# A change to a kernel

A Trainium2 kernel in raw Bass for eight cores. Each change is traced through the code before it is run; then its result is given, and at the end why.

## The inputs

From the reference program:

~~~python
D_MODEL = 2048
BATCH = 4
SEQ = 2048
DEPTH = 1
DEC_BATCH = 128
DEC_SEQ = 4
PAST_LEN = 16384
PAGE_SIZE = 128
MEM_LEN = 256
EPS = 1e-6
CONV_WIDTH = 3
D_CONV = D_MODEL // 2
D_GLA = D_MODEL - D_CONV
GLA_HEADS = 4
GLA_DV = D_GLA // GLA_HEADS
GLA_DK = GLA_DV // 2
GLA_RANK = 16
GLA_TAU = 16.0
GLA_CHUNK = 64
X_HEADS = 4
X_HD = D_MODEL // X_HEADS
D_FF = 5632
SIZES_IN = (D_CONV, D_CONV, D_CONV, GLA_HEADS * GLA_DK, GLA_HEADS * GLA_DK,
            GLA_HEADS * GLA_DV, GLA_HEADS * GLA_DV, GLA_RANK)
N_IN = sum(SIZES_IN)
kernel_name = "hymba_conv_gla_memxattn_convffn_step"
def setup_inputs(seed: int = 0) -> dict:
    key = jax.random.key(seed)
    ks = iter(jax.random.split(key, 40))
    def nrm(shape, scale):
        return jax.random.normal(next(ks), shape, jnp.float32) * scale
    def gain(shape):
        return 1.0 + nrm(shape, 0.02)
    L = DEPTH
    return {
        "x_prompt": nrm((BATCH, SEQ, D_MODEL), 1.0),
        "x_sample": nrm((DEC_BATCH, DEC_SEQ, D_MODEL), 1.0),
        "mem_prompt": nrm((BATCH, MEM_LEN, D_MODEL), 1.0),
        "cache_conv": nrm((L, DEC_BATCH, CONV_WIDTH - 1, D_CONV), 0.5),
        "state_gla": nrm((L, DEC_BATCH, GLA_HEADS, GLA_DK, GLA_DV), 0.3),
        "cache_ffn": nrm((L, DEC_BATCH, CONV_WIDTH - 1, D_FF), 1.0),
        "cache_mem_k": nrm((L, DEC_BATCH, MEM_LEN, X_HEADS, X_HD), 1.0),
        "cache_mem_v": nrm((L, DEC_BATCH, MEM_LEN, X_HEADS, X_HD), 1.0),
        "norm_mix": gain((L, D_MODEL)),
        "w_in": nrm((L, D_MODEL, N_IN), D_MODEL ** -0.5),
        "conv_w": nrm((L, CONV_WIDTH, D_CONV), CONV_WIDTH ** -0.5),
        "w_gate2": nrm((L, GLA_RANK, GLA_HEADS * GLA_DK), GLA_RANK ** -0.5),
        "b_gate": nrm((L, GLA_HEADS * GLA_DK), 0.1),
        "gla_norm": gain((L, D_GLA)),
        "w_out": nrm((L, D_MODEL, D_MODEL), D_MODEL ** -0.5),
        "norm_x": gain((L, D_MODEL)),
        "norm_mem": gain((L, D_MODEL)),
        "w_xq": nrm((L, D_MODEL, D_MODEL), D_MODEL ** -0.5),
        "w_xk": nrm((L, D_MODEL, D_MODEL), D_MODEL ** -0.5),
        "w_xv": nrm((L, D_MODEL, D_MODEL), D_MODEL ** -0.5),
        "w_xo": nrm((L, D_MODEL, D_MODEL), D_MODEL ** -0.5),
        "norm_ffn": gain((L, D_MODEL)),
        "w_ffn_gate": nrm((L, D_MODEL, D_FF), D_MODEL ** -0.5),
        "w_ffn_up": nrm((L, D_MODEL, D_FF), D_MODEL ** -0.5),
        "ffn_conv_w": nrm((L, CONV_WIDTH, D_FF), CONV_WIDTH ** -0.5),
        "ffn_conv_b": nrm((L, D_FF), 0.02),
        "w_ffn_down": nrm((L, D_FF, D_MODEL), D_FF ** -0.5),
        "norm_final": gain((D_MODEL,)),
    }
~~~

## The kernel

This version passes the check below. Parts that the changes do not touch are left out, as marked.

~~~python
import numpy as np
from contextlib import ExitStack
import concourse.bass as bass
import concourse.mybir as mybir
from concourse.bass_utils import run_bass_kernel_spmd
F32 = mybir.dt.float32
BF16 = mybir.dt.bfloat16
ALU = mybir.AluOpType
AF = mybir.ActivationFunctionType
AX = mybir.AxisListType
D = 2048
KC = 16
NT = 1092
NP = 1020
C3 = [(0, 364), (364, 728), (728, 1092)]
C3P = [(0, 340), (340, 680), (680, 1020)]
NSEQ = 16
DFF = 5632
FC = 44
EPS = 1e-6
QSC = 128 ** -0.5
XSC = 512 ** -0.5
TILES = [(0, 68)] + [(68 + 128 * i, 128) for i in range(8)]
TILESP = [(128 * i, min(128, NP - 128 * i)) for i in range(8)]
FG = [(0, 4), (4, 12), (12, 20), (20, 28), (28, 36), (36, 44)]
ESZ = {F32: 4, BF16: 2}
G8 = 8
NGR = 229376 // G8
UNIT = 2048
GI = dict(mix=0, x=1, mem=2, ffn=3, fin=4)
CF_AT = {}
CF_N = 0
# ... lines 33 to 35 left out
CB_N = 384 + NT
CLAST = [(0, 448), (448, 896), (896, 1092)]
class Sched:
    def __init__(self, nc, es):
# ... lines 40 to 42 left out
        self.sems = [es.enter_context(nc.semaphore('sem_' + k)) for k in ['pe', 'act', 'dve', 'pool']]
        self.pools = {'w': (4, 20), 's': (20, 52)}
        self.ns = 52
        self.sems += [es.enter_context(nc.semaphore('dsem%d' % i)) for i in range(4, self.ns)]
# ... lines 47 to 56 left out
        free = 1
# ... lines 58 to 82 left out
    def merged(self, aps):
        sp = sorted({s for a in aps if a is not None for s in self.spans(a)})
        out = []
        for l, h in sp:
            if out and l <= out[-1][1] and (l < NGR) == (out[-1][0] < NGR):
                out[-1][1] = max(out[-1][1], h)
            else:
                out.append([l, h])
        return out
    def wait(self, eng, s, v):
        if self.know[eng][s] >= v:
            return
        self.engs[eng].wait_ge(self.sems[s], int(v))
        self.know[eng][s] = v
        i = v // 16 - 1 if s >= 4 else v - 1
        np.maximum(self.know[eng], self.snap[s][i], out=self.know[eng])
# ... lines 99 to 114 left out
        def sn(s):
            v = need[s]
            return self.snap[s][v // 16 - 1 if s >= 4 else v - 1]
# ... lines 118 to 120 left out
    def commit(self, eng, s, v, rs, ws):
        self.snap[s].append(self.know[eng].copy())
        for l, h in ws:
            self.W[:, l:h] = 0
            self.R[:, l:h] = 0
            self.W[s, l:h] = v
        for l, h in rs:
            self.R[s, l:h] = v
    def op(self, eng, fn, r=(), w=()):
        rs, ws = self.merged(r), self.merged(w)
        self.sync(eng, rs, ws)
        s = self.src[eng]
        fn().then_inc(self.sems[s], 1)
        self.val[s] += 1
        self.commit(eng, s, int(self.val[s]), rs, ws)
    def mms(self, items):
        pe = self.nc.tensor
        def fn():
            last = None
            for (o, l, r, st, sp) in items:
                last = pe.matmul(o, lhsT=l, rhs=r, start=st, stop=sp, skip_group_check=True)
            return last
        self.op('pe', fn, r=[x[1] for x in items] + [x[2] for x in items], w=[x[0] for x in items])
    def trs(self, items):
        pe = self.nc.tensor
        def fn():
            last = None
            for (o, i, ident) in items:
                last = pe.transpose(out=o, in_=i, identity=ident)
            return last
        self.op('pe', fn, r=[x[1] for x in items] + [x[2] for x in items], w=[x[0] for x in items])
    def dma(self, eng, out, in_, dst=None, src=None):
        pool = 'w' if eng == 'pool' else 's'
        lo, hi = self.pools[pool]
# ... lines 155 to 163 left out
        self.commit(eng, s, int(self.val[s]), rs, ws)
    def load(self, eng, out, in_):
        self.dma(eng, out, in_, dst=out)
    def store(self, eng, out, in_):
        self.dma(eng, out, in_, src=in_)
    def finish(self):
        for s in range(self.ns):
            if self.val[s] > 0:
                self.wait('sp', s, int(self.val[s]))
class Ring:
    def __init__(self, S, ws, units):
        self.S = S
        self.ws = ws
        self.units = units
        self.q = []
        self.issued = 0
        self.used = 0
        self.head = 0
        self.live = {}
    def add(self, src, *shape):
        self.q.append((src, shape))
    def need(self, i):
        n = 1
        for x in self.q[i][1]:
            n *= x
        return n, -(-n // UNIT)
    def pump(self):
        while self.issued < len(self.q):
# ... lines 192 to 201 left out
            self.issued += 1
    def get(self):
        i = self.used
        self.used += 1
        assert i < self.issued, "no room for a slab"
        n, u = self.need(i)
        at = self.live[i][0]
        shape = self.q[i][1]
        flat = self.ws[:, at * UNIT:at * UNIT + n]
        names = ['a', 'b', 'c'][:len(shape)]
        if len(shape) == 1:
            return i, flat
        return i, flat.rearrange("p (%s) -> p %s" % (' '.join(names), ' '.join(names)), **dict(zip(names, shape)))
    def free(self, i):
        del self.live[i]
        self.pump()
def build():
    nc = bass.Bass("TRN2", target_bir_lowering=False)
    es = ExitStack()
    S = Sched(nc, es)
    pe, act, dve, pool, sp = nc.tensor, nc.scalar, nc.vector, nc.gpsimd, nc.sync
    def din(name, shape):
        return nc.dram_tensor(name, shape, F32, kind="ExternalInput").ap()
    def dout(name, shape):
        return nc.dram_tensor(name, shape, F32, kind="ExternalOutput").ap()
    x_all = din("x_all", [D, NT])
    x_pre = din("x_pre", [D, NP])
# ... lines 229 to 238 left out
    w_k = din("w_k", [4, 128, KC * 128])
    w_q = din("w_q", [4, 128, KC * 128])
    w_v = din("w_v", [4, 128, KC * 256])
# ... lines 242 to 254 left out
    o_mk = dout("o_mk", [D, 256])
    o_mv = dout("o_mv", [256, D])
    o_gla_s = dout("o_gla_s", [NSEQ, 128, 1024])
    B0 = (nc.sbuf_base + 63) // 64 * 64
    TOP = nc.sbuf_usable_end
    OFF = {}
    def at(name, shape, dt, off):
        n = ESZ[dt]
        for x in shape[1:]:
            n *= x
        assert off % 32 == 0 and off + n <= TOP, (name, off, n, TOP)
        t = nc.alloc_sbuf_tensor_at("s_" + name, shape, dt, offset=off)
        S.base[t.name] = ('sb', off)
        OFF[name] = off
        return t
    def r32(x):
        return (x + 31) // 32 * 32
    def stack(off, specs):
        out = {}
        for name, shape, dt in specs:
            out[name] = at(name, shape, dt, off)
            n = ESZ[dt]
            for x in shape[1:]:
                n *= x
            off = r32(off + n)
        return out, off
    def ps(name, shape, bank):
        t = es.enter_context(nc.psum_tensor(name, shape, F32))
        S.base[t.name] = ('ps', bank * 2048)
        return t
    P, off = stack(B0, [("identb", [128, 128], BF16), ("onesb", [128, 128], BF16), ("onesf", [128, 128], F32),
                        ("cf", [128, CF_N], F32), ("stat", [128, 64], F32)])
    RAo = r32(off)
    RBo = RAo + 34944
    RHo = RBo + 34944
    WSo = RHo + 69888
    Xo = WSo + 6 * 4096
    Eo = Xo + 8192
    Zo = Eo + 16384
    RA = at("RA", [128, KC, NT], BF16, RAo)
    RB = at("RB", [128, KC, NT], BF16, RBo)
    RH = at("RH", [128, KC, NT], F32, RHo)
    WS = at("ws", [128, 8 * UNIT], BF16, WSo)
    identb, onesb, onesf, cf, stat = P["identb"], P["onesb"], P["onesf"], P["cf"], P["stat"]
    ring = Ring(S, WS, 6)
    def cfv(name):
        a, n = CF_AT[name]
        return cf[:, a:a + n]
    gains = cfv("gains").rearrange("p (g c) -> p g c", g=5)
    convw = cfv("convw").rearrange("p (k c) -> p k c", k=3)
    fcw = cfv("fcw").rearrange("p (k c) -> p k c", k=3)
# ... lines 306 to 309 left out
    selm = cfv("selm")
    pa = ps("pa", [128, 3, 512], 0)
    pb = ps("pb", [128, 3, 512], 3)
    pc = ps("pc", [128, 512], 6)
    pd = ps("pd", [128, 512], 7)
    SETS = [pa, pb]
    pcb = pc[:].bitcast(BF16)
    pdb = pd[:].bitcast(BF16)
    def v3(pset, w=364, n=128):
        return pset[0:n, :, 0:w]
    def t3(t, c=3):
        return t.rearrange("p (c t) -> p c t", c=c)
    def A_(out, in_, func, scale=None, bias=None, accum=None, extra=()):
        kw = {}
        rd = [in_] + list(extra)
        if scale is not None:
            kw['scale'] = scale
            if not isinstance(scale, float):
                rd.append(scale)
        if bias is not None:
            kw['bias'] = bias
            if not isinstance(bias, float):
                rd.append(bias)
        wr = [out]
        if accum is not None:
            kw['accum_out'] = accum
            wr.append(accum)
        S.op('act', lambda: act.activation(out=out, in_=in_, func=func, **kw), r=rd, w=wr)
    def AC(out, in_):
        S.op('act', lambda: act.copy(out=out, in_=in_), r=[in_], w=[out])
    def TT(out, a, b, op, eng='dve'):
        e = dve if eng == 'dve' else pool
        S.op(eng, lambda: e.tensor_tensor(out=out, in0=a, in1=b, op=op), r=[a, b], w=[out])
    def TS(out, a, s1, op0, s2=None, op1=None, eng='dve'):
        e = dve if eng == 'dve' else pool
        rd = [a] + [x for x in (s1, s2) if x is not None and not isinstance(x, float)]
        kw = dict(scalar1=s1, scalar2=s2, op0=op0)
        if op1 is not None:
            kw['op1'] = op1
        S.op(eng, lambda: e.tensor_scalar(out=out, in0=a, **kw), r=rd, w=[out])
    def STT(out, a, s, b, op0, op1):
        rd = [a, b] + ([] if isinstance(s, float) else [s])
        S.op('dve', lambda: dve.scalar_tensor_tensor(out=out, in0=a, scalar=s, in1=b, op0=op0, op1=op1), r=rd, w=[out])
    def RCP(out, a):
        S.op('dve', lambda: dve.reciprocal(out=out, in_=a), r=[a], w=[out])
    MUL, ADD = ALU.mult, ALU.add
    def unit(pset, wl, xT, ncol=128, nk=KC, order='c', chunks=C3, ks=None):
        ks = list(range(nk)) if ks is None else ks
        if order == 'c':
            for ci, (a, b) in enumerate(chunks):
                S.mms([(pset[0:ncol, ci, 0:b - a], wl(k), xT(k)[:, a:b], k == ks[0], k == ks[-1]) for k in ks])
        else:
            for k in ks:
                unit_k(pset, wl, xT, k, k == ks[0], k == ks[-1], ncol, chunks)
    def unit_k(pset, wl, xT, k, first, last, ncol=128, chunks=C3):
        S.mms([(pset[0:ncol, ci, 0:b - a], wl(k), xT(k)[:, a:b], first, last) for ci, (a, b) in enumerate(chunks)])
    def xa(k):
        return RA[:, k, :]
    def stats(acc, chunks, banks, ln_out, rs_out, rs2_out=None):
        for ci, (a, b) in enumerate(chunks):
            bk = banks[ci % len(banks)]
            S.mms([(bk[:, 0:b - a], onesf[:, :], acc[:, a:b], True, True)])
            A_(ln_out[:, a:b], bk[:, 0:b - a], AF.Ln, scale=1.0 / D, bias=EPS)
        n = chunks[-1][1]
        if rs2_out is not None:
            A_(rs_out[:, 0:n], ln_out[:, 0:n], AF.Exp, scale=-0.5)
            A_(rs2_out[:, 0:n], ln_out[:, 0:n], AF.Exp, scale=-1.0)
        else:
            A_(rs_out[:, 0:n], ln_out[:, 0:n], AF.Exp, scale=-0.5)
    Z, zoff = stack(Zo, [("maskC", [128, 128], BF16), ("mask0", [128, 128], BF16), ("smask", [128, NT], BF16),
                         ("wg2", [16, 512], BF16), ("g1T", [16, NT], BF16), ("g1Tp", [16, NP], BF16),
                         ("expL", [128, 4, 25], F32), ("Sst", [128, 4, 256], F32), ("Sbb", [128, 2, 1024], BF16),
                         ("rcol", [128, 32], F32), ("pcc", [128, 8, 32], F32), ("utl", [128, 8, 34], F32),
                         ("memz", [128, 3, 256], BF16), ("wg1", [128, KC, 16], BF16)])
    maskC, mask0, smask, wg2, g1T, g1Tp = Z["maskC"], Z["mask0"], Z["smask"], Z["wg2"], Z["g1T"], Z["g1Tp"]
    expL, Sst, Sbb_t, rcol, pcc, utl, memz = Z["expL"], Z["Sst"], Z["Sbb"], Z["rcol"], Z["pcc"], Z["utl"], Z["memz"]
    Sbb = [Sbb_t[:, i, :].rearrange("p (h v) -> p h v", h=4) for i in range(2)]
    qt = at("qt", [128, 4, NT], BF16, RHo)
    kt = at("kt", [128, 4, NT], BF16, RHo + 8736)
    vt = at("vt", [128, 9, 1024], BF16, RHo + 17472)
    rstd = at("rstd", [128, NT], F32, RHo + 35904)
    rstd2 = at("rstd2", [128, NT], F32, RHo + 40288)
    R2 = RHo + 44672
    scr = [at("scr%d" % i, [128, NT], F32, R2 + 4384 * i) for i in range(4)]
    rstdp = at("rstdp", [128, NP], F32, R2 + 17536)
    khTp = at("khTp", [128, NP], BF16, R2 + 21632)
    rstdm = at("rstdm", [128, 256], F32, R2 + 23680)
    memt_t = at("memt", [128, 1, 256], BF16, R2 + 24704)
    khp = at("khp", [128, 8, 128], BF16, Xo)
    vp = at("vp", [128, 8, 256], BF16, Xo + 2048)
    ostg = at("ostg", [128, 2, 256], F32, Xo + 6144)
    mema = at("mema", [128, 8, 256], BF16, RHo + 40288)
    memb = at("memb", [128, 4, 256], BF16, RBo + 32640)
    memT = [mema[:, k, :] for k in range(8)] + [memb[:, k, :] for k in range(4)] + [memz[:, k, :] for k in range(3)] + [memt_t[:, 0, :]]
    mkT = at("mkT", [128, KC, 256], BF16, Eo)
    mvb = at("mvb", [128, 2, D], BF16, Eo + 8192)
    xTp = at("xTp", [128, KC, NP], BF16, RBo)
    stg = [at("stg%d" % i, [128, 2, NT], F32, RHo + 8736 * i) for i in range(4)]
    sqs = [at("sqs%d" % i, [128, 2, NT], F32, R2 + 8736 * i) for i in range(2)]
    acc0 = at("acc0", [128, NT], F32, R2 + 17536)
    lnb = at("lnb", [128, NT], F32, RHo + 40288)
    stgp = [at("stgp%d" % i, [128, NP], F32, Eo + 4096 * i) for i in range(4)]
    sqp = [at("sqp%d" % i, [128, NP], F32, Xo + 4096 * i) for i in range(2)]
    memst = at("memst", [128, KC, 256], F32, Eo)
    memsq = at("memsq", [128, 4, 256], F32, Xo)
    with nc.allow_non_contiguous_dma(reason="small constant loads"):
        S.load('sp', cf[:, :], cf_d)
        S.load('pool', identb[:, :], cb_d[:, 0:128])
        S.load('pool', wg2[:, :], wg2_d)
        S.load('pool', maskC[:, :], cb_d[:, 128:256])
        S.load('pool', mask0[:, :], cb_d[:, 256:384])
        S.load('pool', smask[:, :], cb_d[:, 384:384 + NT])
    S.load('pool', Z['wg1'][:, :, :], w_g1.rearrange('p (k n) -> p k n', k=KC))
    S.op('dve', lambda: dve.memset(onesb[:, :], 1.0), w=[onesb[:, :]])
    S.op('dve', lambda: dve.memset(onesf[:, :], 1.0), w=[onesf[:, :]])
    TS(negb, negb, -1.0, MUL)
    wg1 = Z["wg1"]
    NMEM = [3, 3, 3, 3]
    mem_src = [(w_xk, c) for c in range(8)] + [(w_xv, c) for c in range(8)]
    mi = 0
    for h in range(4):
        ring.add(w_k[h], KC, 128)
        ring.add(w_q[h], KC, 128)
        ring.add(w_v[h], KC, 256)
        for _ in range(NMEM[h]):
            ring.add(mem_src[mi][0][mem_src[mi][1]], KC, 256)
            mi += 1
    for j in range(4):
        ring.add(mem_src[mi][0][mem_src[mi][1]], KC, 256)
        ring.add(w_r[j], KC, 256)
        mi += 1
    for j in range(8):
        ring.add(w_conv[j], 3, KC, 128)
    for j in range(8):
        ring.add(w_out[j], KC, 256)
    for j in range(2):
        ring.add(w_xq[j], KC, 256)
    CORD = [list('KKFKKFVVVV')] * 3 + [list('KFKFKFKFVVVV')]
    for h in range(4):
        cnt = dict(K=0, V=0, F=0)
        for o in CORD[h]:
            n = cnt[o]
            cnt[o] += 1
            if o == 'K':
                ring.add(cmk_d[h, n], 16, 256)
            elif o == 'V':
                ring.add(cmv_d[h, n], 8, 512)
            elif h < 3:
                ring.add(w_xq[2 * (h + 1) + n], KC, 256)
            else:
                ring.add(w_xo[0, n], 8, 512)
    for q4 in range(4):
        ring.add(w_xo[1, q4], 8, 512)
    di = 0
    for gi, (f0, f1) in enumerate(FG):
        ng = f1 - f0
        if gi == 0:
            ring.add(w_fgu[f0], 2, KC, 128)
        for c in range(f0 + 1, f1):
            ring.add(w_fgu[c], 2, KC, 128)
        if gi + 1 < len(FG):
            ring.add(w_fgu[f1], 2, KC, 128)
        for q in range(ng // 2):
            ring.add(w_fd[di], ng, 4096 // ng)
            di += 1
    ring.pump()
    x_r = x_all.rearrange("(k p) t -> p k t", p=128)
    for p in range(8):
        st = stg[p % 4]
        sq = sqs[p % 2]
        S.load('sp', st[:, :, :], x_r[:, 2 * p:2 * p + 2, :])
        A_(sq[:, :, :], st[:, :, :], AF.Square)
        A_(RA[:, 2 * p, :], st[:, 0, :], AF.Copy, scale=gains[:, 0, 2 * p:2 * p + 1])
        TS(RA[:, 2 * p + 1, :], st[:, 1, :], gains[:, 0, 2 * p + 1:2 * p + 2], MUL)
        if p == 0:
            TT(acc0[:, :], sq[:, 0, :], sq[:, 1, :], ADD)
        else:
            TT(acc0[:, :], acc0[:, :], sq[:, 0, :], ADD)
            TT(acc0[:, :], acc0[:, :], sq[:, 1, :], ADD)
    ik, wk = ring.get()
    for k in range(KC):
        unit_k(pa, lambda kk: wg1[:, kk, :], xa, k, k == 0, k == KC - 1, ncol=16)
        unit_k(pb, lambda kk: wk[:, kk, :], xa, k, k == 0, k == KC - 1)
    stats(acc0, C3, [pc, pd], lnb, rstd)
    def rcols(row, tiles, c0):
        S.mms([(pd[0:n, i:i + 1], row[0:1, a:a + n], onesf[0:1, 0:1], True, True) for i, (a, n) in enumerate(tiles)])
        for i, (a, n) in enumerate(tiles):
            if n < 128:
                AC(rcol[0:n, c0 + i:c0 + i + 1], pd[0:n, i:i + 1])
        full = [i for i, (a, n) in enumerate(tiles) if n == 128]
        AC(rcol[:, c0 + full[0]:c0 + full[-1] + 1], pd[:, full[0]:full[-1] + 1])
    rcols(rstd, TILES, 0)
    TT(t3(g1T[:, :]), v3(pa, 364, 16), t3(rstd[0:16, :]), MUL)
    def gate(h, gT, chunks, dst, n):
        for ci, (a, b) in enumerate(chunks):
            bank = (pc, pd)[ci % 2]
            S.mms([(bank[:, 0:b - a], wg2[:, h * 128:(h + 1) * 128], gT[:, a:b], True, True)])
            A_(dst[:, a:b], bank[:, 0:b - a], AF.Exp, scale=-1.0, bias=negb[:, h:h + 1])
        A_(dst[:, 0:n], dst[:, 0:n], AF.Ln, scale=1.0, bias=1.0)
    def scan(dst, m, src):
        S.op('dve', lambda: dve.tensor_tensor_scan(out=dst, data0=m, data1=src, initial=0.0, op0=MUL, op1=ADD),
             r=[m, src], w=[dst])
    def gate_main(h):
        gate(h, g1T, C3, scr[0], NT)
        scan(scr[0][:, :], smask[:, :], scr[0][:, :])
        for (e0, c, st_, n) in ((0, 195, 128, 8), (8, 67, 1, 1), (9, 3, 4, 16)):
            A_(expL[:, h, e0:e0 + n], scr[0][:, c:c + st_ * (n - 1) + 1:st_], AF.Exp, scale=-1.0 / 16)
        A_(scr[1][:, :], scr[0][:, :], AF.Exp, scale=1.0 / 16)
        TT(scr[1][:, :], scr[1][:, :], rstd[:, :], MUL)
        A_(scr[2][:, :], scr[0][:, :], AF.Exp, scale=-1.0 / 16)
        TT(scr[2][:, :], scr[2][:, :], rstd[:, :], MUL)
    def gate_pre(h):
        gate(h, g1Tp, C3P, scr[3], NP)
        scan(scr[3][:, 0:NP], onesf[:, 0:1].broadcast_to([128, NP]), scr[3][:, 0:NP])
        nb = stat[:, 0:1]
        TS(nb, scr[3][:, NP - 1:NP], -1.0 / 16, MUL)
        A_(scr[3][:, 0:NP], scr[3][:, 0:NP], AF.Exp, scale=1.0 / 16, bias=nb)
        TT(scr[3][:, 0:NP], scr[3][:, 0:NP], rstdp[:, :], MUL)
    vb = [0]
    def v_tiles(wv, xT, tiles, c0, out):
        for p in range(0, len(tiles), 2):
            bank = (pc, pd)[vb[0] % 2]
            vb[0] += 1
            for i, (a, n) in enumerate(tiles[p:p + 2]):
                S.mms([(bank[0:n, i * 256:(i + 1) * 256], xT[:, k, a:a + n], wv[:, k, :], k == 0, k == KC - 1) for k in range(KC)])
            for i, (a, n) in enumerate(tiles[p:p + 2]):
                A_(out(p + i)[0:n], bank[0:n, i * 256:(i + 1) * 256], AF.Copy, scale=rcol[0:n, c0 + p + i:c0 + p + i + 1])
    mem_n = [0]
    mb = [0]
    def mem_slab():
        c = mem_n[0]
        mem_n[0] += 1
        i, w = ring.get()
        for j in range(2):
            bank = (pc, pd)[mb[0] % 2]
            so = mb[0] % 2
            mb[0] += 1
            if c < 8:
                blk = 2 * c + j
                S.mms([(bank[:, 0:256], w[:, k, j * 128:(j + 1) * 128], memT[k], k == 0, k == KC - 1) for k in range(KC)])
                TT(ostg[:, so, :], bank[:, 0:256], rstdm[:, :], MUL)
                AC(mkT[:, blk, :], ostg[:, so, :])
                S.store('sp', o_mk[blk * 128:(blk + 1) * 128, :], ostg[:, so, :])
            else:
                cc = c - 8
                S.mms([(bank[:, 0:256], memT[k][:, j * 128:(j + 1) * 128], w[:, k, :], k == 0, k == KC - 1) for k in range(KC)])
                A_(ostg[:, so, :], bank[:, 0:256], AF.Copy, scale=rcol[:, 20 + j:21 + j])
                AC(mvb[:, j, cc * 256:(cc + 1) * 256], ostg[:, so, :])
                S.store('sp', o_mv[j * 128:(j + 1) * 128, cc * 256:(cc + 1) * 256], ostg[:, so, :])
        ring.free(i)
    def xpa(k):
        return xTp[:, k, :]
    gate_main(0)
    TT(t3(kt[:, 0, :]), v3(pb), t3(scr[1][:, :]), MUL)
    iq, wq_ = ring.get()
    unit(pa, lambda k: wq_[:, k, :], xa)
    STT(t3(qt[:, 0, :]), v3(pa), QSC, t3(scr[2][:, :]), MUL, MUL)
    ring.free(iq)
    iv, wv_ = ring.get()
    v_tiles(wv_, RA, TILES, 0, lambda t: vt[:, t, 0:256])
    for k in range(KC):
        sb_ = stgp[k % 4]
        sq = sqp[k % 2]
        S.load('sp', sb_[:, :], x_pre[k * 128:(k + 1) * 128, :])
        A_(sq[:, :], sb_[:, :], AF.Square)
        if k % 2 == 0:
            A_(xTp[:, k, :], sb_[:, :], AF.Copy, scale=gains[:, 0, k:k + 1])
        else:
            TS(xTp[:, k, :], sb_[:, :], gains[:, 0, k:k + 1], MUL)
        if k == 0:
            TS(acc0[:, 0:NP], sq[:, :], 1.0, MUL)
        else:
            TT(acc0[:, 0:NP], acc0[:, 0:NP], sq[:, :], ADD)
        unit_k(pa, lambda kk: wg1[:, kk, :], xpa, k, k == 0, k == KC - 1, 16, C3P)
        unit_k(pb, lambda kk: wk[:, kk, :], xpa, k, k == 0, k == KC - 1, 128, C3P)
    ring.free(ik)
    stats(acc0, C3P, [pc, pd], rstdp, rstdp)
    rcols(rstdp, TILESP, 9)
    TT(t3(g1Tp[:, :]), v3(pa, 340, 16), t3(rstdp[0:16, :]), MUL)
    S.load('sp', memst[:, :, :], mem.rearrange("p (k m) -> p k m", k=KC))
    gate_pre(0)
    TT(t3(khTp[:, :]), v3(pb, 340), t3(scr[3][:, 0:NP]), MUL)
    for q in range(4):
        A_(memsq[:, :, :], memst[:, 4 * q:4 * q + 4, :], AF.Square)
        for k in range(4):
            if q == 0 and k == 0:
                TS(rstdm[:, :], memsq[:, 0, :], 1.0, MUL)
            else:
                TT(rstdm[:, :], rstdm[:, :], memsq[:, k, :], ADD)
    for k in range(KC):
        if k % 2:
            TS(memT[k], memst[:, k, :], gains[:, 2, k:k + 1], MUL)
        else:
            A_(memT[k], memst[:, k, :], AF.Copy, scale=gains[:, 2, k:k + 1])
    S.mms([(pc[:, 0:256], onesf[:, :], rstdm[:, :], True, True)])
    A_(rstdm[:, :], pc[:, 0:256], AF.Ln, scale=1.0 / D, bias=EPS)
    A_(rstdm[:, :], rstdm[:, :], AF.Exp, scale=-0.5)
    S.mms([(pd[:, j:j + 1], rstdm[0:1, j * 128:(j + 1) * 128], onesf[0:1, 0:1], True, True) for j in range(2)])
    AC(rcol[:, 20:22], pd[:, 0:2])
    for h in range(4):
        if h > 0:
            ik, wk = ring.get()
            unit(pa, lambda k: wk[:, k, :], xa)
            TT(t3(kt[:, h, :]), v3(pa), t3(scr[1][:, :]), MUL)
            unit(pb, lambda k: wk[:, k, :], xpa, chunks=C3P)
            TT(t3(khTp[:, :]), v3(pb, 340), t3(scr[3][:, 0:NP]), MUL)
            ring.free(ik)
            iq, wq_ = ring.get()
            unit(pa, lambda k: wq_[:, k, :], xa)
            STT(t3(qt[:, h, :]), v3(pa), QSC, t3(scr[2][:, :]), MUL, MUL)
            ring.free(iq)
            iv, wv_ = ring.get()
            v_tiles(wv_, RA, TILES, 0, lambda t: vt[:, t, h * 256:(h + 1) * 256])
        if h < 3:
            gate_main(h + 1)
        v_tiles(wv_, xTp, TILESP, 9, lambda t: vp[:, t, :])
        ring.free(iv)
        if h < 3:
            gate_pre(h + 1)
        S.trs([(pcb[0:n, t * 128:(t + 1) * 128], khTp[:, a:a + n], identb[:, :]) for t, (a, n) in enumerate(TILESP)])
        AC(khp[:, 0:7, :], pcb[:, 0:896].rearrange("p (t d) -> p t d", t=7))
        AC(khp[0:124, 7, :], pcb[0:124, 896:1024])
        mem_slab()
        S.mms([(pd[:, 0:256], khp[0:n, t, :], vp[0:n, t, :], t == 0, t == 7) for t, (a, n) in enumerate(TILESP)])
        AC(Sbb[0][:, h, :], pd[:, 0:256])
        AC(Sst[:, h, :], pd[:, 0:256])
        for _ in range(NMEM[h] - 1):
            mem_slab()
    rn = 0
    for j2 in range(4):
        mem_slab()
        i, w = ring.get()
        for j in range(2):
            jj = 2 * j2 + j
            pset = SETS[rn % 2]
            t_ = scr[rn % 2]
            rn += 1
            unit(pset, lambda k: w[:, k, j * 128:(j + 1) * 128], xa)
            TT(t3(t_[:, :]), v3(pset), t3(rstd[:, :]), MUL)
            A_(t_[:, :], t_[:, :], AF.Silu)
            TS(RB[:, 8 + jj, :], t_[:, :], glan[:, jj:jj + 1], MUL)
        ring.free(i)
    A_(rstd2[:, :], rstd[:, :], AF.Square)
    Bt, boff = stack(R2, [("t1", [128, NT], F32), ("t2", [128, NT], F32), ("t3", [128, NT], F32),
                          ("osb", [128, 1024], F32), ("sqb", [128, 1024], BF16), ("rstdg", [128, 512], F32),
                          ("khT", [128, 4, 128], BF16), ("khat", [128, 4, 128], BF16), ("Am", [128, 4, 128], BF16)])
    assert boff <= RHo + 69888
    Bs, boff = stack(OFF["smask"], [("sbs0", [128, 4, 256], BF16), ("sbs1", [128, 4, 256], BF16),
                                            ("khm0", [128, 4, 128], BF16), ("khm1", [128, 4, 128], BF16)])
    assert boff <= OFF["expL"]
    s0b = [at("s0b%d" % i, [128, 4, 256], F32, Xo + 4096 * i) for i in range(2)]
    t1, t2, t3b, osb, sqb, rstdg = Bt["t1"], Bt["t2"], Bt["t3"], Bt["osb"], Bt["sqb"], Bt["rstdg"]
    khT, khat, Am = Bt["khT"], Bt["khat"], Bt["Am"]
    sbs = [Bs["sbs0"], Bs["sbs1"]]
    khm = [Bs["khm0"], Bs["khm1"]]
    S.load('sp', pcc[:, :, :], cconv_d.rearrange("p (j r) -> p j r", j=8))
    def taps(cc, u, w3, c, p3):
        y3 = cc[:, 0:64].rearrange("p (s t) -> p s t", s=16)
        u3 = u[:, 0:64].rearrange("p (s t) -> p s t", s=16)
        for (tap, sh) in ((1, 1), (0, 2)):
            wc = w3[:, tap, c:c + 1]
            STT(cc[:, 64 + sh:NT], u[:, 64:NT - sh], wc, cc[:, 64 + sh:NT], MUL, ADD)
            STT(y3[:, :, sh:4], u3[:, :, 0:4 - sh], wc, y3[:, :, sh:4], MUL, ADD)
        STT(y3[:, :, 0:1], p3[:, :, 1:2], w3[:, 1, c:c + 1], y3[:, :, 0:1], MUL, ADD)
        STT(y3[:, :, 0:2], p3[:, :, 0:2], w3[:, 0, c:c + 1], y3[:, :, 0:2], MUL, ADD)
    def tails(dst, u):
        AC(dst[:, 0:32].rearrange("p (s r) -> p s r", s=16), u[:, 0:64].rearrange("p (s t) -> p s t", s=16)[:, :, 2:4])
        AC(dst[:, 32:34], u[:, NT - 2:NT])
    def conv_gen():
        for jj in range(8):
            i, w = ring.get()
            for u in range(3):
                for ci, (a, b) in enumerate(C3):
                    bank = pa[:, ci, 0:b - a]
                    S.mms([(bank, w[:, u, k, :], RA[:, k, a:b], k == 0, k == KC - 1) for k in range(KC)])
                    if u == 0:
                        TT(t1[:, a:b], bank, rstd2[:, a:b], MUL)
                    elif u == 1:
                        TT(t3b[:, a:b], bank, rstd[:, a:b], MUL)
                    else:
                        TT(t1[:, a:b], bank, t1[:, a:b], MUL)
                    if u == 2 and ci == 2:
                        ring.free(i)
                        tails(utl[:, jj, :], t1)
                        A_(t2[:, :], t1[:, :], AF.Copy, scale=convw[:, 2, jj:jj + 1])
                        taps(t2, t1, convw, jj, pcc[:, jj, :].rearrange("p (s r) -> p s r", s=16))
                        TT(RB[:, jj, :], t2[:, :], t3b[:, :], MUL, eng='pool')
                    yield
    cg_it = conv_gen()
    def fill(n):
        for _ in range(n):
            next(cg_it, None)
    def post(c0, n, evac):
        o3 = osb[:, 0:8 * n].rearrange("p (b t) -> p b t", b=8)
        o4 = osb[:, 0:8 * n].rearrange("p (h c t) -> p h c t", h=4, c=2)
        A_(sqb[:, 0:8 * n], osb[:, 0:8 * n] if evac else pb[:, 0:2, :].rearrange("p b t -> p (b t)"), AF.Square)
        def part2():
            S.mms([(pc[:, h * n:(h + 1) * n], onesb[:, :], sqb[:, (h * 2 + vc) * n:(h * 2 + vc + 1) * n], vc == 0, vc == 1)
                   for h in range(4) for vc in range(2)])
            A_(rstdg[:, 0:4 * n], pc[:, 0:4 * n], AF.Ln, scale=1.0 / 256, bias=EPS)
            A_(rstdg[:, 0:4 * n], rstdg[:, 0:4 * n], AF.Exp, scale=-0.5)
            r4 = rstdg[:, 0:4 * n].rearrange("p (h t) -> p h t", h=4).unsqueeze(2).broadcast_to([128, 4, 2, n])
            src = o4 if evac else pb[:, 0:2, :].rearrange("p b (h c t) -> p (b h) c t", h=2, c=2)
            TT(o4, src, r4, MUL)
            TT(RB[:, 8:16, c0:c0 + n], o3, RB[:, 8:16, c0:c0 + n], MUL)
        return part2
    def AT(c0, n, mask):
        S.mms([(pc[0:n, h * n:(h + 1) * n], kt[:, h, c0:c0 + n], qt[:, h, c0:c0 + n], True, True) for h in range(4)])
        TT(Am[0:n, :, 0:n], pc[0:n, 0:4 * n].rearrange("p (h t) -> p h t", h=4),
           mask[0:n, 0:n].unsqueeze(1).broadcast_to([n, 4, n]), MUL)
    def khat_T(n):
        S.trs([(pdb[0:n, h * 128:(h + 1) * 128], khT[:, h, 0:n], identb[:, :]) for h in range(4)])
        AC(khat[0:n, :, :], pdb[0:n, 0:512].rearrange("p (h d) -> p h d", h=4))
    DS = [pb[:, 2, 0:256], pb[:, 2, 256:512], pd[:, 0:256], pd[:, 256:512]]
    def ds_mm(kh, n, t):
        S.mms([(DS[h], kh[0:n, h, :], vt[0:n, t, h * 256:(h + 1) * 256], True, True) for h in range(4)])
    def st_upd(dst, e):
        for h in range(4):
            STT(dst[:, h, :], dst[:, h, :], expL[:, h, e:e + 1], DS[h], MUL, ADD)
    def s0_load(q_):
        S.load('sp', s0b[q_ % 2][:, :, :], sgla_d[q_].rearrange("p (h v) -> p h v", h=4))
    s0_load(0)
    s0_load(1)
    AT(0, 68, mask0)
    for h in range(4):
        TT(khT[:, h, 0:64].rearrange("p (s t) -> p s t", s=16), kt[:, h, 0:64].rearrange("p (s t) -> p s t", s=16),
           expL[:, h, 9:25].unsqueeze(2).broadcast_to([128, 16, 4]), MUL)
        TS(khT[:, h, 64:68], kt[:, h, 64:68], expL[:, h, 8:9], MUL)
    khat_T(68)
    fill(2)
    for b_ in range(8):
        h, vc = b_ // 2, b_ % 2
        S.mms([(pb[:, b_ // 4, (b_ % 4) * 68:(b_ % 4 + 1) * 68], vt[0:68, 0, b_ * 128:(b_ + 1) * 128], Am[0:68, h, 0:68], True, True),
               (pb[:, b_ // 4, 272 + (b_ % 4) * 4:276 + (b_ % 4) * 4], Sbb[0][:, h, vc * 128:(vc + 1) * 128], qt[:, h, 64:68], True, True)])
    for s_ in range(NSEQ):
        s2 = s_ % 2
        AC(sbs[s2][:, :, :], s0b[s2][:, :, :])
        TS(khm[s2][0:68, :, :], khat[0:68, :, :], selm[0:68, s_:s_ + 1], MUL)
        S.mms([(pc[:, b_ * 64 + 4 * s_:b_ * 64 + 4 * s_ + 4], sbs[s2][:, b_ // 2, (b_ % 2) * 128:(b_ % 2 + 1) * 128],
                qt[:, b_ // 2, 4 * s_:4 * s_ + 4], True, True) for b_ in range(8)])
        ds_mm(khm[s2], 68, 0)
        st_upd(s0b[s2], 9 + s_)
        S.store('sp', o_gla_s[s_].rearrange("p (h v) -> p h v", h=4), s0b[s2][:, :, :])
        if s_ + 2 < NSEQ:
            s0_load(s_ + 2)
        fill(1 + s_ % 2)
    TS(khm[0][0:68, :, :], khat[0:68, :, :], selm[0:68, 16:17], MUL)
    ds_mm(khm[0], 68, 0)
    st_upd(Sst, 8)
    AC(Sbb[1], Sst[:, :, :])
    o68 = osb[:, 0:544].rearrange("p (b t) -> p b t", b=8)
    AC(o68[:, :, 0:64], pc[:, :].rearrange("p (b t) -> p b t", b=8))
    for g in range(2):
        AC(o68[:, 4 * g:4 * g + 4, 64:68], pb[:, g, 272:288].rearrange("p (b t) -> p b t", b=4))
        TT(o68[:, 4 * g:4 * g + 4, :], pb[:, g, 0:272].rearrange("p (b t) -> p b t", b=4), o68[:, 4 * g:4 * g + 4, :], ADD)
    fill(2)
    p2 = post(0, 68, True)
    ring.units = 8
    ring.pump()
    cur = 1
    for ci in range(1, 9):
        c0 = 68 + 128 * (ci - 1)
        for h in range(4):
            TS(khT[:, h, :], kt[:, h, c0:c0 + 128], expL[:, h, ci - 1:ci], MUL)
        fill(1)
        p2()
# ... lines 776 to 802 left out
    def pset_next():
        un[0] += 1
        return SETS[un[0] % 2]
    def resid(dm, pset, gi, sq, acc, rstart):
        TT(t3(RH[:, dm, :]), v3(pset), t3(RH[:, dm, :]), ADD)
        if gi is None:
            return
        A_(RA[:, dm, :], RH[:, dm, :], AF.Copy, scale=gains[:, gi, dm:dm + 1])
        A_(sq[:, :], RH[:, dm, :], AF.Square)
        if rstart:
            TS(acc[:, :], sq[:, :], 1.0, MUL)
        else:
            TT(acc[:, :], acc[:, :], sq[:, :], ADD, eng='pool')
    for dm in range(KC):
        S.load('sp', RH[:, dm, :], x_r[:, dm, :])
    KO = list(range(8, 16)) + list(range(8))
    for j2 in range(8):
# ... lines 820 to 825 left out
        ring.free(i)
    def q_unit(w, j, blk, pset, order='c'):
        unit(pset, lambda k: w[:, k, j * 128:(j + 1) * 128], xa, order=order)
        STT(t3(RB[:, blk, :]), v3(pset), XSC, t3(rstdx[:, :]), MUL, MUL)
# ... lines 830 to 844 left out
    def pbank():
        pbk[0] += 1
        return pbk[0] % 3
    def softmax(src, n, m, slot, c0):
        mx = stat[0:n, c0:c0 + m]
        sm = stat[0:n, c0 + 2:c0 + 2 + m]
        S.op('dve', lambda: dve.tensor_reduce(out=mx, in_=src, op=ALU.max, axis=AX.X, negate=True), r=[src], w=[mx])
        for i in range(m):
            A_(Pt[0:n, slot, i * 256:(i + 1) * 256], src[:, i, :], AF.Exp, scale=1.0, bias=stat[0:n, c0 + i:c0 + i + 1],
               accum=stat[0:n, c0 + 2 + i:c0 + 3 + i])
        RCP(sm, sm)
        for i in range(m):
            TS(Pt[0:n, slot, i * 256:(i + 1) * 256], Pt[0:n, slot, i * 256:(i + 1) * 256], stat[0:n, c0 + 2 + i:c0 + 3 + i], MUL)
    def wo_unit(w, p, dm, j, pset, gi=None, order='c'):
        unit(pset, lambda k: w[:, k, j * 128:(j + 1) * 128], lambda k: RB[:, 8 * p + k, :], nk=8, order=order)
        resid(dm, pset, gi, sqf, accf, dm == 0)
# ... lines 861 to 891 left out
            def tr():
                S.trs([(pcb[:, (mc * 2 + i) * 128:(mc * 2 + i + 1) * 128],
                        Pt[:, tp % 2, i * 256 + mc * 128:i * 256 + (mc + 1) * 128], identb[:, :])
                       for mc in range(2) for i in range(2)])
                a = 68 + 256 * tp
                AC(PT[:, :, a:a + 256], pcb[:, 0:512].rearrange("p (c t) -> p c t", c=2))
            return tr
        def kgroup(sg):
            i, w = ring.get()
            for s4 in range(4):
                s_ = 4 * sg + s4
                S.mms([(pd[0:68, 0:256], qpad[:, dc, 68 * s_:68 * s_ + 68], w[:, s4 * 4 + dc, :], s_ == 0 and dc == 0, False)
                       for dc in range(4)])
            ring.free(i)
# ... lines 906 to 968 left out
    cc = at("cc", [128, NT], F32, Eo + 8768)
    ub = at("ub", [128, NT], F32, Eo)
    def aslot(fc):
        return RB[:, fc % 16, :]
    def down(gi):
        f0, f1 = FG[gi]
        ng = f1 - f0
        nb = 32 // ng
        for q in range(ng // 2):
            i, w = ring.get()
            for j in range(nb):
                dm = q * nb + j
                pset = pset_next()
                unit(pset, lambda k: w[:, k, j * 128:(j + 1) * 128], lambda k: aslot(f0 + k), nk=ng)
                TT(t3(RH[:, dm, :]), v3(pset), t3(RH[:, dm, :]), ADD)
            ring.free(i)
# ... lines 985 to 1022 left out
    BANKS = [(pa, 0), (pb, 0), (pa, 1), (pb, 1), (pa, 2), (pb, 2)]
# ... lines 1024 to 1046 left out
    for i, _ in sl:
# ... lines 1048 to 1054 left out
    def put(name, v):
        a, n = CF_AT[name]
        cf[:, a:a + n] = np.asarray(v, np.float32).reshape(128, n)
# ... lines 1058 to 1080 left out
def fm_slabs(w, cw):
    k, n = w.shape[0] // 128, w.shape[1] // cw
    return w.reshape(k, 128, n, cw).transpose(2, 1, 0, 3).reshape(n, 128, k * cw)
_W_CACHE = {}
# ... lines 1085 to 1112 left out
    x_pre = np.zeros((NP, D), np.float32)
# ... lines 1114 to 1132 left out
_NC_CACHE = {}
def kernel(**inputs):
# ... lines 1135 to 1141 left out
    R = res.results
# ... lines 1143 to 1173 left out
~~~

## The check

Each version is built for the chip and then run in the instruction-level simulator with its race detector on. The run must end, and the outputs must be finite and agree with the reference within bounds. A version can fail by a data race, a semaphore race, a deadlock, NaN or inf, wrong values, a read of memory that it has not written, or a refusal by the build. The simulator fills memory that was never written with NaN and refuses most reads of bytes that still belong to an earlier tile.

## Change 1, to the kernel above

~~~diff
--- before.py
+++ after.py
@@ -424,20 +424,27 @@
     S.op('dve', lambda: dve.memset(onesf[:, :], 1.0), w=[onesf[:, :]])
     TS(negb, negb, -1.0, MUL)
     wg1 = Z["wg1"]
-    NMEM = [3, 3, 3, 3]
     mem_src = [(w_xk, c) for c in range(8)] + [(w_xv, c) for c in range(8)]
-    mi = 0
-    for h in range(4):
+    mem_src = [w_[c] for w_, c in mem_src]
+    def add_mem(n):
+        for _ in range(n):
+            ring.add(mem_src.pop(0), KC, 256)
+    ring.add(w_k[0], KC, 128)
+    ring.add(w_q[0], KC, 128)
+    ring.add(w_v[0], KC, 256)
+    ring.add(w_k[1], KC, 128)
+    ring.add(w_q[1], KC, 128)
+    add_mem(2)
+    ring.add(w_v[1], KC, 256)
+    add_mem(4)
+    for h in (2, 3):
         ring.add(w_k[h], KC, 128)
+        add_mem(1)
         ring.add(w_q[h], KC, 128)
         ring.add(w_v[h], KC, 256)
-        for _ in range(NMEM[h]):
-            ring.add(mem_src[mi][0][mem_src[mi][1]], KC, 256)
-            mi += 1
+        add_mem(4)
     for j in range(4):
-        ring.add(mem_src[mi][0][mem_src[mi][1]], KC, 256)
         ring.add(w_r[j], KC, 256)
-        mi += 1
     for j in range(8):
         ring.add(w_conv[j], 3, KC, 128)
     for j in range(8):
@@ -535,60 +542,98 @@
             for i, (a, n) in enumerate(tiles[p:p + 2]):
                 A_(out(p + i)[0:n], bank[0:n, i * 256:(i + 1) * 256], AF.Copy, scale=rcol[0:n, c0 + p + i:c0 + p + i + 1])
     mem_n = [0]
-    mb = [0]
-    def mem_slab():
-        c = mem_n[0]
+    mem_cur = [None]
+    def mem_block():
+        n = mem_n[0]
         mem_n[0] += 1
-        i, w = ring.get()
-        for j in range(2):
-            bank = (pc, pd)[mb[0] % 2]
-            so = mb[0] % 2
-            mb[0] += 1
-            if c < 8:
-                blk = 2 * c + j
-                S.mms([(bank[:, 0:256], w[:, k, j * 128:(j + 1) * 128], memT[k], k == 0, k == KC - 1) for k in range(KC)])
-                TT(ostg[:, so, :], bank[:, 0:256], rstdm[:, :], MUL)
-                AC(mkT[:, blk, :], ostg[:, so, :])
-                S.store('sp', o_mk[blk * 128:(blk + 1) * 128, :], ostg[:, so, :])
-            else:
-                cc = c - 8
-                S.mms([(bank[:, 0:256], memT[k][:, j * 128:(j + 1) * 128], w[:, k, :], k == 0, k == KC - 1) for k in range(KC)])
-                A_(ostg[:, so, :], bank[:, 0:256], AF.Copy, scale=rcol[:, 20 + j:21 + j])
-                AC(mvb[:, j, cc * 256:(cc + 1) * 256], ostg[:, so, :])
-                S.store('sp', o_mv[j * 128:(j + 1) * 128, cc * 256:(cc + 1) * 256], ostg[:, so, :])
-        ring.free(i)
+        c, j = n // 2, n % 2
+        if j == 0:
+            mem_cur[0] = ring.get()
+        i, w = mem_cur[0]
+        bank = (pc, pd)[n % 2]
+        so = n % 2
+        if c < 8:
+            S.mms([(bank[:, 0:256], w[:, k, j * 128:(j + 1) * 128], memT[k], k == 0, k == KC - 1) for k in range(KC)])
+            TT(ostg[:, so, :], bank[:, 0:256], rstdm[:, :], MUL)
+            AC(mkT[:, n, :], ostg[:, so, :])
+            S.store('sp', o_mk[n * 128:(n + 1) * 128, :], ostg[:, so, :])
+        else:
+            cc = c - 8
+            S.mms([(bank[:, 0:256], memT[k][:, j * 128:(j + 1) * 128], w[:, k, :], k == 0, k == KC - 1) for k in range(KC)])
+            A_(ostg[:, so, :], bank[:, 0:256], AF.Copy, scale=rcol[:, 20 + j:21 + j])
+            TS(mvb[:, j, cc * 256:(cc + 1) * 256], bank[:, 0:256], rcol[:, 20 + j:21 + j], MUL)
+            S.store('sp', o_mv[j * 128:(j + 1) * 128, cc * 256:(cc + 1) * 256], ostg[:, so, :])
+        if j == 1:
+            ring.free(i)
     def xpa(k):
         return xTp[:, k, :]
+    pre_k = [0]
+    def pre_chunks(n):
+        for _ in range(n):
+            k = pre_k[0]
+            if k == KC:
+                return
+            pre_k[0] += 1
+            sb_ = stgp[k % 4]
+            sq = sqp[k % 2]
+            S.load('sp', sb_[:, :], x_pre[k * 128:(k + 1) * 128, :])
+            A_(sq[:, :], sb_[:, :], AF.Square)
+            TS(xTp[:, k, :], sb_[:, :], gains[:, 0, k:k + 1], MUL)
+            if k == 0:
+                TS(acc0[:, 0:NP], sq[:, :], 1.0, MUL, eng='pool')
+            else:
+                TT(acc0[:, 0:NP], acc0[:, 0:NP], sq[:, :], ADD, eng='pool')
+    def k_main(h, w, done=False):
+        if not done:
+            unit(pa, lambda k: w[:, k, :], xa)
+        TT(t3(kt[:, h, :]), v3(pb if done else pa), t3(scr[1][:, :]), MUL)
+    def q_main(h):
+        i, w = ring.get()
+        unit(pa, lambda k: w[:, k, :], xa)
+        STT(t3(qt[:, h, :]), v3(pa), QSC, t3(scr[2][:, :]), MUL, MUL)
+        ring.free(i)
+    def k_pre(w):
+        unit(pb, lambda k: w[:, k, :], xpa, chunks=C3P)
+        TT(t3(khTp[:, :]), v3(pb, 340), t3(scr[3][:, 0:NP]), MUL)
+    def v_main(h, w, a=0, b=9):
+        v_tiles(w, RA, TILES[a:b], a, lambda t: vt[:, a + t, h * 256:(h + 1) * 256])
+    def kh_T():
+        S.trs([(pcb[0:n, t * 128:(t + 1) * 128], khTp[:, a:a + n], identb[:, :]) for t, (a, n) in enumerate(TILESP)])
+        AC(khp[:, 0:7, :], pcb[:, 0:896].rearrange("p (t d) -> p t d", t=7))
+        AC(khp[0:124, 7, :], pcb[0:124, 896:1024])
+    def S_pre(h):
+        S.mms([(pd[:, 0:256], khp[0:n, t, :], vp[0:n, t, :], t == 0, t == 7) for t, (a, n) in enumerate(TILESP)])
+        AC(Sbb[0][:, h, :], pd[:, 0:256])
+        AC(Sst[:, h, :], pd[:, 0:256])
+    pre_chunks(4)
     gate_main(0)
-    TT(t3(kt[:, 0, :]), v3(pb), t3(scr[1][:, :]), MUL)
-    iq, wq_ = ring.get()
-    unit(pa, lambda k: wq_[:, k, :], xa)
-    STT(t3(qt[:, 0, :]), v3(pa), QSC, t3(scr[2][:, :]), MUL, MUL)
-    ring.free(iq)
-    iv, wv_ = ring.get()
-    v_tiles(wv_, RA, TILES, 0, lambda t: vt[:, t, 0:256])
-    for k in range(KC):
-        sb_ = stgp[k % 4]
-        sq = sqp[k % 2]
-        S.load('sp', sb_[:, :], x_pre[k * 128:(k + 1) * 128, :])
-        A_(sq[:, :], sb_[:, :], AF.Square)
-        if k % 2 == 0:
-            A_(xTp[:, k, :], sb_[:, :], AF.Copy, scale=gains[:, 0, k:k + 1])
-        else:
-            TS(xTp[:, k, :], sb_[:, :], gains[:, 0, k:k + 1], MUL)
-        if k == 0:
-            TS(acc0[:, 0:NP], sq[:, :], 1.0, MUL)
-        else:
-            TT(acc0[:, 0:NP], acc0[:, 0:NP], sq[:, :], ADD)
-        unit_k(pa, lambda kk: wg1[:, kk, :], xpa, k, k == 0, k == KC - 1, 16, C3P)
-        unit_k(pb, lambda kk: wk[:, kk, :], xpa, k, k == 0, k == KC - 1, 128, C3P)
-    ring.free(ik)
+    k_main(0, None, True)
+    q_main(0)
+    iv0, wv0 = ring.get()
+    pre_chunks(2)
+    v_main(0, wv0, 0, 4)
+    pre_chunks(3)
+    gate_main(1)
+    v_main(0, wv0, 4, 8)
+    pre_chunks(4)
+    v_main(0, wv0, 8, 9)
+    ik1, wk1 = ring.get()
+    k_main(1, wk1)
+    pre_chunks(3)
+    q_main(1)
     stats(acc0, C3P, [pc, pd], rstdp, rstdp)
     rcols(rstdp, TILESP, 9)
-    TT(t3(g1Tp[:, :]), v3(pa, 340, 16), t3(rstdp[0:16, :]), MUL)
     S.load('sp', memst[:, :, :], mem.rearrange("p (k m) -> p k m", k=KC))
+    unit(pb, lambda k: wg1[:, k, :], xpa, 16, chunks=C3P)
+    TT(t3(g1Tp[:, :]), v3(pb, 340, 16), t3(rstdp[0:16, :]), MUL)
+    unit(pb, lambda k: wk[:, k, :], xpa, chunks=C3P)
+    ring.free(ik)
     gate_pre(0)
     TT(t3(khTp[:, :]), v3(pb, 340), t3(scr[3][:, 0:NP]), MUL)
+    v_tiles(wv0, xTp, TILESP, 9, lambda t: vp[:, t, :])
+    ring.free(iv0)
+    kh_T()
+    gate_pre(1)
     for q in range(4):
         A_(memsq[:, :, :], memst[:, 4 * q:4 * q + 4, :], AF.Square)
         for k in range(4):
@@ -601,43 +646,51 @@
             TS(memT[k], memst[:, k, :], gains[:, 2, k:k + 1], MUL)
         else:
             A_(memT[k], memst[:, k, :], AF.Copy, scale=gains[:, 2, k:k + 1])
+    k_pre(wk1)
+    ring.free(ik1)
+    S_pre(0)
     S.mms([(pc[:, 0:256], onesf[:, :], rstdm[:, :], True, True)])
     A_(rstdm[:, :], pc[:, 0:256], AF.Ln, scale=1.0 / D, bias=EPS)
     A_(rstdm[:, :], rstdm[:, :], AF.Exp, scale=-0.5)
     S.mms([(pd[:, j:j + 1], rstdm[0:1, j * 128:(j + 1) * 128], onesf[0:1, 0:1], True, True) for j in range(2)])
     AC(rcol[:, 20:22], pd[:, 0:2])
-    for h in range(4):
-        if h > 0:
-            ik, wk = ring.get()
-            unit(pa, lambda k: wk[:, k, :], xa)
-            TT(t3(kt[:, h, :]), v3(pa), t3(scr[1][:, :]), MUL)
-            unit(pb, lambda k: wk[:, k, :], xpa, chunks=C3P)
-            TT(t3(khTp[:, :]), v3(pb, 340), t3(scr[3][:, 0:NP]), MUL)
-            ring.free(ik)
-            iq, wq_ = ring.get()
-            unit(pa, lambda k: wq_[:, k, :], xa)
-            STT(t3(qt[:, h, :]), v3(pa), QSC, t3(scr[2][:, :]), MUL, MUL)
-            ring.free(iq)
-            iv, wv_ = ring.get()
-            v_tiles(wv_, RA, TILES, 0, lambda t: vt[:, t, h * 256:(h + 1) * 256])
+    kh_T()
+    gate_main(2)
+    for _ in range(4):
+        mem_block()
+    iv, wv_ = ring.get()
+    v_main(1, wv_)
+    gate_pre(2)
+    v_tiles(wv_, xTp, TILESP, 9, lambda t: vp[:, t, :])
+    ring.free(iv)
+    mem_block()
+    S_pre(1)
+    for _ in range(7):
+        mem_block()
+    for h in (2, 3):
+        ik, wk = ring.get()
+        k_main(h, wk)
+        k_pre(wk)
+        ring.free(ik)
+        mem_block()
+        kh_T()
+        q_main(h)
+        mem_block()
+        iv, wv_ = ring.get()
         if h < 3:
             gate_main(h + 1)
+        v_main(h, wv_)
+        if h < 3:
+            gate_pre(h + 1)
         v_tiles(wv_, xTp, TILESP, 9, lambda t: vp[:, t, :])
         ring.free(iv)
-        if h < 3:
-            gate_pre(h + 1)
-        S.trs([(pcb[0:n, t * 128:(t + 1) * 128], khTp[:, a:a + n], identb[:, :]) for t, (a, n) in enumerate(TILESP)])
-        AC(khp[:, 0:7, :], pcb[:, 0:896].rearrange("p (t d) -> p t d", t=7))
-        AC(khp[0:124, 7, :], pcb[0:124, 896:1024])
-        mem_slab()
-        S.mms([(pd[:, 0:256], khp[0:n, t, :], vp[0:n, t, :], t == 0, t == 7) for t, (a, n) in enumerate(TILESP)])
-        AC(Sbb[0][:, h, :], pd[:, 0:256])
-        AC(Sst[:, h, :], pd[:, 0:256])
-        for _ in range(NMEM[h] - 1):
-            mem_slab()
+        mem_block()
+        S_pre(h)
+        for _ in range(7):
+            mem_block()
+    assert mem_n[0] == 32
     rn = 0
     for j2 in range(4):
-        mem_slab()
         i, w = ring.get()
         for j in range(2):
             jj = 2 * j2 + j
~~~

### Trace

1. Hunks in order.
 - Ring list: K/Q/V slabs of heads 0 and 1 are queued early and memory slabs are interleaved; `w_r` stands alone. Touches the six ring units.
 - `mem_slab` becomes `mem_block` (one bank, half a slab): pc/pd, `ostg`, `mkT`, `mvb`. `mvb` is now filled by DVE from PSUM.
 - `pre_chunks` moves the prefix loads (`stgp`, `sqp`, `xTp`, `acc0`) earlier and puts the sums on Pool. Helpers `k_main`, `q_main`, `k_pre`, `v_main`, `kh_T`, `S_pre` are new.
 - The prologue runs heads 0 and 1 interleaved: pa, pb, `scr`, `khTp`, `khp`, `vp`.
 - After the unchanged memory-norm block, `k_pre(wk1)`, `S_pre(0)` and a new head loop follow.
 - The `w_r` loop loses its memory slab.

2. Does the get order match the add order? Adds: k0 q0 v0 k1 q1 m0 m1 v1 m2–m5 k2 m6 q2 v2 m7–m10 k3 m11 q3 v3 m12–m15, then `w_r`. Gets: k0, q0, v0, `ik1`=k1, q1, four blocks (m0, m1), v1, 1+7 blocks (m2–m5), k2, block 12 (m6), q2, block 13 (same slab through `mem_cur`), v2, blocks 14–21 (m7–m10). Head 3 takes k3, m11, q3, v3 and blocks 24–31. The total is 32 blocks and 16 slabs, matching `assert mem_n[0] == 32`.

3. Is there room at each `get`? `pump` is left out, so its exact placement is not visible. Sizes are k, q = 1 unit and v, memory = 2. The first fill is k0 at 0, q0 at 1, v0 at 2–3, k1 at 4, q1 at 5: six units, all five wanted before anything else. `ring.free(ik)` opens 0–1 for m0, `free(iv0)` opens 2–3 for m1, and `free(ik1)` opens 4–5 for v1. All three precede their gets. In the middle, k2 at 2, m6 at 3–4, q2 at 5, v2 at 0–1 fit after m3, m4, m5 are freed. Late, k3 at 4, m11 at 0–1, q3 at 2, v3 at 3–4 once k3 is freed. A plain wrapping allocator never runs short.

4. Does `gate_main(1)` destroy head 0's factors? It rewrites `scr[1]` and `scr[2]`; their head-0 readers, `k_main(0, None, True)` and `q_main(0)`, are issued earlier. `gate_main(2)` likewise follows `k_main(1)` and `q_main(1)`. `gate_pre(1)` rewrites `scr[3]` after `TT(t3(khTp...)` for head 0. These values survive.

5. Are the prefix chunks complete before use? The counts 4+2+3+4+3 give 16, before `stats(acc0, C3P, ...)`. `acc0[:, 0:NP]` spans R2+17536 to R2+21616, and `khTp` begins at R2+21632. `rstdp` shares the base with `acc0`, but each chunk of Ln writes only columns whose sum was already read. The Pool operands are SBUF fp32, so no PSUM access occurs on Pool. `pb` of head 0 main is read by `k_main` before the prefix units reuse it.

6. `v_main(0, wv0, 4, 8)` uses `TILES[4:8]`, c0 = 4, output index a + t: rcol columns 4–7 and vt tiles 4–7. The last trip handles tile 8 with rcol 8. Indices agree with the old single call.

7. `khp` and `vp` of head 0 now have longer lives. For head 0 the order is: `v_tiles(wv0, xTp, ... vp[:, t, :])`, `kh_T()` writing `khp`, `gate_pre(1)`, the memory-norm block, `k_pre(wk1)`, then `S_pre(0)` reading `khp` and `vp`. `k_pre(wk1)` overwrites `khTp` only after the transposes read it, which is harmless. What else lies at Xo between write and read?
 - `khp` at Xo: 8·128·2 = 2048 bytes, Xo to Xo+2048.
 - `vp` at Xo+2048: 8·256·2 = 4096 bytes, to Xo+6144.
 - `memsq = at("memsq", [128, 4, 256], F32, Xo)`: 4·256·4 = 4096 bytes, Xo to Xo+4096.

 The memory block runs `A_(memsq[:, :, :], ..., AF.Square)` four times, q = 0..3. Each trip covers all of `khp` and tiles 0–3 of `vp`. Formerly these squares preceded every write of `khp` and `vp`; now they fall between the writes and the matmul.

8. Could the scheduler protect the old values? `op` calls `self.sync(eng, rs, ws)` and `commit` marks writes; that can order accesses but cannot keep two tensors in the same bytes. No line refills `khp` or `vp` before `S_pre(0)`: the next `kh_T()` and `v_tiles(... vp ...)` come after it. The loss is certain on every schedule.

9. What does `S_pre(0)` then read? `khp[0:n, t, d]` is at byte 256t + 2d, so even d names the low half of an fp32 square from q = 3 and odd d its high half. A low half holds essentially arbitrary mantissa bits; read as bf16, its exponent field is all ones about once in 256. Each even d contracts over 1020 token rows, so about four inf/NaN entries enter nearly every even column's sum. `vp` tiles 0–3 have the same defect. The product reaches pd, then `Sbb[0][:, 0, :]` and `Sst[:, 0, :]`. `Sbb[0]` feeds the first chunk's output matmul and `st_upd(Sst, 8)` carries `Sst` on, so non-finite values spread into mixer outputs. A core with zero prefix does not escape: inf times zero is NaN.

10. Could the read itself be refused as another tile's data? The bytes were written, first under `khp` and later under `memsq`. These are fixed-offset tensors, and no printed line gives them an owner that would be checked. This remains an alternative to NaN.

11. In `mem_block` from n = 16, ACT reads `bank[:, 0:256]` into `ostg` and DVE `TS` reads the same bank into `mvb`. The Trainium skill's PSUM page counts read against read by two engines in one bank and quadrant as a collision. Does anything order them? `sync` and `spans` are partly left out, so that cannot be settled; it also occurs well after `S_pre(0)`.

12. Weighing: slab order, `scr` reuse and rcol indices hold up. The certain fault is `memsq` overwriting live `khp` and half of `vp`, whose bit patterns as bf16 should bring inf/NaN into the state of head 0. A possible unordered double read of pc/pd ranks below. The forecast is failure with NaN or inf; finite wrong values or a refused stale read are less likely.

Verdict before the run: it produces NaN or inf (chance of passing: 4 in 100).

### Result

The version read memory that it had not written, or went out of bounds.

~~~text
RuntimeError: Attempt to read data for sbuf tensor s_khp_79 (id: 42) accessed memory that's potentially conflicting with
  - s_memsq_102 (line 266, 
~~~

## Trying a fix

Step 7 already found this fault, and step 10 allowed for the refusal. The message, cut after "line 266,", names `s_khp_79` as the tensor read and `s_memsq_102` as the conflicting one. The repair puts the last read, `S_pre(0)`, ahead of the squares; no other printed pair repeats it.

~~~diff
--- before.py
+++ after.py
@@ -635,4 +635,5 @@
     kh_T()
     gate_pre(1)
+    S_pre(0)
     for q in range(4):
         A_(memsq[:, :, :], memst[:, 4 * q:4 * q + 4, :], AF.Square)
@@ -649,5 +650,4 @@
     k_pre(wk1)
     ring.free(ik1)
-    S_pre(0)
     S.mms([(pc[:, 0:256], onesf[:, :], rstdm[:, :], True, True)])
     A_(rstdm[:, :], pc[:, 0:256], AF.Ln, scale=1.0 / D, bias=EPS)
~~~

`S_pre(0)` now reads `khp` and `vp` while both are whole, and `memsq` may overwrite them afterwards. `kh_T()` refills `khp` for head 1 after the squares. The matmul uses `pd` after `gate_pre(1)` has read it, and `Sst` and `Sbb` lie outside the memory block's tensors. Slab order and unit counts stay the same. The remaining risk is a hidden second fault, such as the two engines reading one bank in `mem_block`. Chance of passing: 87 in 100.

The patched version passed the check.

The run confirms that head 0's matmul may read `khp` and `vp` before the squares; it was not run on a chip. The patch cures the fault. The squares now come after `S_pre(0)`, which no longer follows `k_pre(wk1)`. Moving the square loop before `v_tiles(wv0, xTp, ...)` would also serve, untested. "no other printed pair repeats it" is false: `memsq` also covers `vp` tiles 0–3, mended by the same move.

## Why change 1 failed

The deciding rule comes from the check's text: the simulator refuses most reads of bytes that still belong to another tile, here the last writer's. In the original kernel the memory-norm block ran before any write of `khp` or `vp`; that order was the protection. A chip would be harmed: provided that `sync`, partly left out, makes the matmul wait for the last writer of its bytes, head 0's state would be built from squares on every schedule.

The trace in hindsight. The cause was right but the predicted form was not: non-finite values were ranked first, and the run stopped earlier at a refused read. Steps 7 and 8 decided the cause.

Step 10 is false in "no printed line gives them an owner that would be checked": the check's text says most such reads are refused, and the message tracks both tensors by name.

Step 12 is false in ranking "a refused stale read" as less likely: that is what happened. Step 9's NaN count was never reached by a run.

Step 3 rested on the left-out `pump`; the patched version uses the same slab order and passed, so the slabs fit. Step 11's double read of pc/pd also stands in the patched version; the simulator accepted it, and with `sync` and `spans` partly left out the chip question stays open.

To carry over. When a reorder lengthens the life of tensors placed at fixed offsets, list every other tensor at those bytes and check that none is written between the new write and the last read. The simulator refuses most such reads before any bad value can spread.
